# A change to a kernel

A Trainium2 kernel in Tile. Each change is traced through the code before it is run; then its result is given, and at the end why.

## The inputs

From the reference program:

~~~python
D_MODEL = 1024
BATCH = 1
SEQ = 256
DEPTH = 2
CTX_LEN = 256
GRID_W = 64
N_MOD = 9
EPS = 1e-6
FFN_RESIDUAL = 0.5
D_FF = 2816
HEAD_DIM = 64
ROPE_PAIRS = HEAD_DIM // 4
ROPE_THETA = 10000.0
BLOCK = 128
A_HEADS = 8
A_KV = 2
WINDOW = 128
B_HEADS = 8
B_KV = 2
C_HEADS = 4
C_HEAD_DIM = 128
C_CONV = 5
MLSTM_CHUNK = 64
F_BIAS_LO = 3.0
F_BIAS_HI = 6.0
A_WIDTH = A_HEADS * HEAD_DIM
A_KV_WIDTH = A_KV * HEAD_DIM
B_WIDTH = B_HEADS * HEAD_DIM
B_KV_WIDTH = B_KV * HEAD_DIM
C_WIDTH = C_HEADS * C_HEAD_DIM
BRANCH_WIDTH = 512
N_BRANCH = 3
IN_SIZES = (A_WIDTH, A_KV_WIDTH, A_KV_WIDTH, B_WIDTH, B_KV_WIDTH, B_KV_WIDTH, C_WIDTH, C_WIDTH, C_WIDTH, C_WIDTH, 4 * C_HEADS, N_BRANCH * D_MODEL)
IN_WIDTH = sum(IN_SIZES)
kernel_name = 'hybrid_diffusion_trunk'
_drawn_inputs = setup_inputs
def setup_inputs(seed: int = 0) -> dict:
    key = jax.random.key(seed)
    ks = jax.random.split(key, 20)
    f32 = jnp.float32
    def nrm(k, shape, scale):
        return jax.random.normal(k, shape, f32) * scale
    L = DEPTH
    i_bias = nrm(ks[15], (L, 2, C_HEADS), 0.1)
    f_bias = jnp.linspace(F_BIAS_LO, F_BIAS_HI, C_HEADS, dtype=f32) + nrm(ks[16], (L, 2, C_HEADS), 0.1)
    return {
        'x': nrm(ks[0], (BATCH, SEQ, D_MODEL), 1.0),
        'c': nrm(ks[1], (BATCH, D_MODEL), 1.0),
        'ctx': nrm(ks[2], (BATCH, CTX_LEN, D_MODEL), 1.0),
        'c_ctx': nrm(ks[3], (D_MODEL,), 1.0),
        'w_ada': nrm(ks[4], (L, D_MODEL, N_MOD * D_MODEL), 0.5 * D_MODEL ** -0.5),
        'b_ada': nrm(ks[5], (L, N_MOD * D_MODEL), 0.01),
        'norm_g': 1.0 + nrm(ks[6], (L, 6, D_MODEL), 0.02),
        'ffn_w_gate': nrm(ks[7], (L, 2, D_MODEL, D_FF), D_MODEL ** -0.5),
        'ffn_w_up': nrm(ks[8], (L, 2, D_MODEL, D_FF), D_MODEL ** -0.5),
        'ffn_w_down': nrm(ks[9], (L, 2, D_FF, D_MODEL), D_FF ** -0.5),
        'w_in': nrm(ks[10], (L, D_MODEL, IN_WIDTH), D_MODEL ** -0.5),
        'attn_sink': nrm(ks[11], (L, A_HEADS), 0.5),
        'qk_norm_g': 1.0 + nrm(ks[12], (L, 2, HEAD_DIM), 0.02),
        'conv_w': nrm(ks[13], (L, C_CONV, 2 * C_WIDTH), C_CONV ** -0.5),
        'conv_b': nrm(ks[14], (L, 2 * C_WIDTH), 0.01),
        'mlstm_gate_b': jnp.stack([i_bias, f_bias], axis=2).reshape(L, 4 * C_HEADS),
        'mlstm_norm_g': 1.0 + nrm(ks[17], (L, C_WIDTH), 0.02),
        'w_branch': nrm(ks[18], (L, N_BRANCH, BRANCH_WIDTH, D_MODEL), BRANCH_WIDTH ** -0.5),
        'w_out': nrm(ks[19], (L, D_MODEL, D_MODEL), D_MODEL ** -0.5),
    }
def setup_inputs(seed=0):
    import zlib
    import numpy as np
    out = dict(_drawn_inputs(seed))
    spreads = {}
    factors = {'norm_g': 3.604,
     'attn_sink': 8.0,
     'qk_norm_g': 8.0,
     'conv_b': 50.845,
     'mlstm_norm_g': 7.449}
    for name, (base, spread) in spreads.items():
        noise = np.random.default_rng([zlib.crc32(name.encode()), seed]).standard_normal(out[name].shape)
        drawn = base * np.exp(spread * noise) if base else spread * noise
        out[name] = __import__('jax').numpy.asarray(drawn.astype(out[name].dtype))
    for name, factor in factors.items():
        out[name] = (out[name] * factor).astype(out[name].dtype)
    return out
~~~

## The kernel

This version passes the check below. Parts that the changes do not touch are left out, as marked.

~~~python
import math
from contextlib import ExitStack, nullcontext
import numpy as np
import concourse.bass as bass
import concourse.tile as tile
from concourse import mybir
from concourse._compat import with_exitstack
F32 = mybir.dt.float32
F32R = mybir.dt.float32r
BF16 = mybir.dt.bfloat16
I32 = mybir.dt.int32
AF = mybir.ActivationFunctionType
ALU = mybir.AluOpType
AX = mybir.AxisListType
P = 128
D = 1024
NK = 8
T = 512
DFF = 2816
NF = 22
FF_PARTS = (8, 7, 7)
EPS = 1e-6
NEG = -1.0e30
ATT_SCALE = 0.125
M_SCALE = 128.0 ** -0.5
RSQRT_SEED = 1597463007.0 - 2.0 ** 30 - 2.0 ** 22
C_QA, C_KA, C_VA, C_QB, C_KB, C_VB, C_QM, C_KM, C_VM, C_OM, C_GM, C_GL = (
    0, 512, 640, 768, 1280, 1408, 1536, 2048, 2560, 3072, 3584, 3600)
FWD_BLK = {2: 0, 3: 1, 0: 2, 1: 3}
BWD_BLK = {3: 0, 2: 1, 1: 2, 0: 3}
SEQ_TB = ({b: t for t, b in FWD_BLK.items()}, {b: t for t, b in BWD_BLK.items()})
BLK = (FWD_BLK, BWD_BLK)
PAIRS = [(i, j) for i in range(4) for j in range(i + 1)]
PAIR_IX = {p: n for n, p in enumerate(PAIRS)}
N_SLOT = 13
SLOT = 2064
URGENT = 400
N_RAW = 4
N_HI = 5
LA_DMA = 3
N_T512 = 8
ATT_LAG = 2
TURN = 2
FIRST = 5
AT = 3
QC = 1
VA, VB = 1, 2
VL = 1, 1, 2
PUT = 5
AX_ = 3
QB = 4
LA_CVT = 2
LA_END = 1
class Builder:
    def __init__(self, ctx, tc, a):
        self.tc, self.nc, self.a = tc, tc.nc, a
        pool = lambda name, bufs, **kw: ctx.enter_context(tc.tile_pool(name=name, bufs=bufs, **kw))
        self.cp = pool("const", 1)
        self.lp = pool("layer", 1)
        self.sp = pool("slots", N_SLOT)
        self.wp = pool("weights", N_HI)
        self.tp = pool("tmp", 2)
        self.dp = pool("spill", 1, space=bass.MemoryType.DRAM)
        self.pp = pool("psum", 8, space=bass.MemoryType.PSUM)
        self.L = {}
        self.Gt = {}
        self.uid = 0
        self.flip = 0
    def nm(self, s):
        self.uid += 1
        return f"{s}_{self.uid}"
    def psum(self):
        return self.pp.tile([P, 512], F32, tag="ps", name=self.nm("ps"))
    def slot(self, shape, dt=F32):
        return self.sp.tile(shape, dt, tag="slot", name=self.nm("slot"))
    def t512(self, shape=None, dt=F32):
        return self.tp.tile(shape or [P, 512], dt, tag="t512", name=self.nm("t5"), bufs=N_T512)
    def t1024(self, shape=None):
        return self.tp.tile(shape or [P, 1024], F32, tag="t1024", name=self.nm("t10"), bufs=4)
    def t1024r(self, shape):
        return self.tp.tile(shape, F32R, tag="t1024", name=self.nm("t10"), bufs=4)
    def small(self, n=8):
        return self.tp.tile([P, n], F32, tag="small", name=self.nm("sm"), bufs=16)
    def wide(self):
        return self.tp.tile([P, 32], F32, tag="wide", name=self.nm("wd"), bufs=3)
    def unit_src(self, key):
        a, kind = self.a, key[0]
        if kind == "ada":
            _, l, m, k = key
            return a["w_ada"][l, k * P:(k + 1) * P, m * D:(m + 1) * D], (D,), False
        if kind == "ada0":
            _, h, k = key
            src = a["w_ada"][0, k * P:(k + 2) * P, 0:2 * D].rearrange("(q p) (m h c) -> p q m h c", p=P, m=2, h=2)
            return src[:, :, :, h, :], (2, 2, 512), False
        if kind == "gu":
            _, l, i, f, w = key
            return a["w_gu"][l, i, f, w], (NK, P), True
        if kind == "down":
            _, l, i, n, fs = key
            f0, nf = fs[0], len(fs)
            src = a["w_down"][l, i, f0 * P:(f0 + nf) * P, n * 512:(n + 1) * 512]
            return src.rearrange("(f p) c -> p f c", p=P), (nf, 512), True
        if kind == "tok":
            _, l, name, ks, n = key
            src = a["w_" + name][l, ks[0] * P:(ks[-1] + 1) * P, :]
            return src.rearrange("(k p) c -> p k c", p=P), (len(ks), n), True
        if kind == "fm":
            _, l, j = key
            return a["w_fm"][l, j], (NK, P), True
        if kind == "br":
            _, l, n, jp = key
            return a["w_br"][l, n, jp], (4, 256), True
        if kind == "out":
            _, l, n, ks = key
            src = a["w_out"][l, ks[0] * P:(ks[-1] + 1) * P, n * 512:(n + 1) * 512]
            return src.rearrange("(k p) c -> p k c", p=P), (len(ks), 512), True
        raise KeyError(key)
    def dma_unit(self, key):
        src, shape, split = self.unit_src(key)
        n = int(np.prod(shape))
        if key[0] == "ada0":
            raw = self.slot([P, *shape])
            for q in range(2):
                self.nc.sync.dma_start(raw[:, q], src[:, q])
            return raw, shape, split
        raw = self.wp.tile([P, n], F32, tag="raw", name=self.nm("raw"), bufs=N_RAW)
        dst = raw if len(shape) == 1 else raw.rearrange("p (a b) -> p a b", a=shape[0])
        self.nc.sync.dma_start(dst, src)
        return raw, shape, split
    def cvt_unit(self, st):
        raw, shape, split = st
        if not split:
            return raw
        n = int(np.prod(shape))
        hi = self.wp.tile([P, n], F32R, tag="hi", name=self.nm("hi"))
        lo = self.wp.tile([P, n], F32R, tag="lo", name=self.nm("lo"))
        self.nc.scalar.activation(out=hi, in_=raw, func=AF.Copy)
        self.nc.vector.tensor_tensor(out=lo, in0=raw, in1=hi.bitcast(F32), op=ALU.subtract)
        v = lambda t: t.rearrange("p (a b) -> p a b", a=shape[0])
        return v(hi), v(lo)
    def run_tasks(self, tasks):
        keys = [k for t in tasks for k in t[0]]
        raws, ready = {}, {}
        nd = ncv = pos = 0
        for ks, fn, *rest in tasks:
            use = pos + len(ks)
            want = min(len(keys), use + (rest[0] if rest else LA_CVT))
            while ncv < want:
                while nd <= ncv:
                    raws[nd] = self.dma_unit(keys[nd])
                    nd += 1
                ready[ncv] = self.cvt_unit(raws.pop(ncv))
                ncv += 1
            while nd < min(len(keys), ncv + LA_DMA):
                raws[nd] = self.dma_unit(keys[nd])
                nd += 1
            fn([ready.pop(i) for i in range(pos, use)])
            pos = use
    def split(self, hi, lo, src):
        self.nc.scalar.activation(out=hi, in_=src, func=AF.Copy)
        self.nc.vector.tensor_tensor(out=lo, in0=src, in1=hi.bitcast(F32), op=ALU.subtract)
    def mm3(self, out, lh, ll, rh, rl, start, stop, **kw):
        mm = self.nc.tensor.matmul
        mm(out, lh, rh, start=start, stop=False, **kw)
        mm(out, lh, rl, start=False, stop=False, **kw)
        mm(out, ll, rh, start=False, stop=stop, **kw)
    def copy(self, out, in_):
        self.flip ^= 1
        if self.flip:
            self.nc.scalar.activation(out=out, in_=in_, func=AF.Copy)
        else:
            self.nc.vector.tensor_copy(out, in_)
# ... lines 173 to 179 left out
        for _ in range(3):
# ... lines 181 to 187 left out
    def consts(self):
        nc, a, cp = self.nc, self.a, self.cp
        def load(name, shape, src):
            t = cp.tile(shape, F32, name=name)
            nc.scalar.dma_start(t, src)
            return t
        self.sc = load("sc", [P, NK, 32], a["cT"])
        self.ident = load("ident", [P, P], a["ident"])
        self.X = [self.slot([P, 2, D]) for s in range(2)]
        self.qrow = self.dp.tile([32, P], F32, name="qrow")
        self.spill = [self.dp.tile([P, 2, D], F32, name=f"spill{s}") for s in range(2)]
        nc.scalar.activation(out=self.sc, in_=self.sc, func=AF.Silu)
        self.load_x(0, nc.scalar)
        self.ada_consts(0)
    def load_x(self, s, eng):
        eng.dma_start(self.X[s], self.a[("x", "ctx")[s]].rearrange("(b p) d -> p b d", p=P))
    def more_consts(self):
        nc, a, cp = self.nc, self.a, self.cp
        def load(name, shape, src):
            t = cp.tile(shape, F32, name=name)
            nc.sync.dma_start(t, src)
            return t
        self.anti = load("anti", [P, P], a["anti"])
        mask = self.t512([P, 2, P])
        nc.sync.dma_start(mask, a["mask"])
        self.cos = load("cos", [P, 2, 64], a["cos"])
        self.sin = load("sin", [P, 2, 64], a["sin"])
        self.ones = cp.tile([P, 1], F32, name="ones")
        nc.vector.memset(self.ones, 1.0)
        self.identr = cp.tile([P, P], F32R, name="identr")
        nc.vector.tensor_copy(self.identr, self.ident)
        self.maskr = cp.tile([P, 3, P], F32R, name="maskr")
# ... lines 220 to 222 left out
    def load_layer(self, name, shape, src, bufs=1):
        t = self.lp.tile(shape, F32, tag=name, name=self.nm(name), bufs=bufs)
        self.nc.scalar.dma_start(t, src)
        return t
    def ada_consts(self, l):
        lp = self.lp
        self.L[l] = dict(
            ngT=self.load_layer("ngT", [P, 6, NK], self.a["ngT"][l], 2),
            bT=self.load_layer("bT", [P, 18, 4], self.a["bT"][l], 2),
            modT=lp.tile([P, 18, 4, 2], F32, tag="modT", name=self.nm("modT"), bufs=2),
            A=lp.tile([P, 3, NK, 2], F32, tag="Amod", name=self.nm("Amod"), bufs=2),
            G=[self.dp.tile([2, D], F32, name=f"gate{l}{k}") for k in range(3)])
    def mixer_consts(self, l):
        nc, a, lp = self.nc, self.a, self.lp
        load = self.load_layer
        self.gqk = load("gqk", [P, 2, 64], a["gqk"][l].partition_broadcast(P))
        self.nsink = load("nsink", [P, 8], a["sink"][l].partition_broadcast(P))
        self.sink = load("sinkr", [P, 8], a["sink"][l].partition_broadcast(P))
        self.gateb = load("gateb", [P, 16], a["gateb"][l].partition_broadcast(P))
        self.mgT = load("mgT", [P, 4], a["mgT"][l])
        self.convw = load("convw", [P, 8, 5], a["convw"][l])
        self.convb = load("convb", [P, 8], a["convb"][l])
# ... lines 245 to 248 left out
        for w in range(2):
            cg = lp.tile([P, 2, 64], F32, tag=f"cosg{w}", name=self.nm("cosg"))
            sg = lp.tile([P, 2, 64], F32, tag=f"sing{w}", name=self.nm("sing"))
# ... lines 252 to 259 left out
    def ada_first(self, h):
        nc, v = self.nc, self.nc.vector
        st = {}
        def mk(k):
            def fn(units):
                if k == 0:
                    st["ps"] = self.psum()
                ps = st["ps"]
                for q in range(2):
                    for m in range(2):
                        r = 64 * q + 32 * m
                        nc.tensor.matmul(ps[r:r + 32, :], self.sc[:, k + q, :], units[0][:, q, m, :],
                                         start=(k == 0), stop=(k == NK - 2), skip_group_check=True)
                if k < NK - 2:
                    return
                src = self.ada_turn(self.ada_row(ps)).rearrange("p (i q m r) -> p q m i r", i=4, q=2, m=2)
                M = self.L[0]
                halves = lambda t: t[:, 0:4].rearrange("p (m h) i -> p h m i", h=2)[:, h]
                for s in range(2):
                    o = halves(M["modT"][:, :, :, s])
                    v.tensor_tensor(out=o, in0=src[:, 0, :, :, s], in1=halves(M["bT"]), op=ALU.add)
                    v.tensor_tensor(out=o, in0=src[:, 1, :, :, s], in1=o, op=ALU.add)
                    v.scalar_tensor_tensor(out=M["A"][:, 0, 4 * h:4 * h + 4, s], in0=M["modT"][:, 2 + h, :, s], scalar=1.0,
                                           in1=M["ngT"][:, 0, 4 * h:4 * h + 4], op0=ALU.add, op1=ALU.mult)
            return fn
        return [([("ada0", h, k)], mk(k), 0 if h else LA_CVT) for k in range(0, NK, 2)]
    def ada_tasks(self, l, ms):
        nc, v = self.nc, self.nc.vector
        out, due = [], []
        def block(m):
            st = {}
            def product(k):
                def fn(units):
                    if k == 0 and l not in self.L:
                        self.ada_consts(l)
                    if k == 0:
                        st["acc"] = [self.t1024() for _ in range(2)]
                    for s in range(2):
                        c, acc = self.sc[:, k, s:s + 1], st["acc"][s]
                        if k == 0:
                            v.tensor_scalar(out=acc, in0=units[0], scalar1=c, scalar2=None, op0=ALU.mult)
                        else:
                            v.scalar_tensor_tensor(out=acc, in0=units[0], scalar=c, in1=acc, op0=ALU.mult, op1=ALU.add)
                return fn
            def reduce(_):
                ps = st["ps"] = self.psum()
                for j in range(2):
                    for s in range(2):
                        r = 64 * j + 32 * s
                        nc.tensor.matmul(ps[r:r + 32, :], self.ones.to_broadcast([P, 32]),
                                         st["acc"][s][:, j * 512:(j + 1) * 512], start=True, stop=True)
                if m % 3 == 2:
                    self.ada_gate(l, m // 3, ps)
                else:
                    st["row"] = self.ada_row(ps)
            def put(_):
                if m % 3 < 2:
                    src = self.ada_turn(st["row"]).rearrange("p (i j s r) -> p j i s r", i=4, j=2, s=2)
                    self.ada_put(l, m, src[:, :, :, :, 0])
# ... lines 319 to 327 left out
    def ada_row(self, ps):
        row = self.t512()
        self.copy(row, ps)
        return row
    def ada_turn(self, row):
        pt = self.psum()
        for i in range(4):
            self.nc.tensor.transpose(pt[:, i * P:(i + 1) * P], row[:, i * P:(i + 1) * P], self.ident)
        return pt
    def ada_put(self, l, m, src):
        v = self.nc.vector
        M = self.L[l]
# ... lines 340 to 342 left out
        if m % 3 == 1:
            k = m // 3
            A = M["A"][:, k].rearrange("p (c i) s -> p c i s", c=2)
# ... lines 346 to 363 left out
    def gate_task(self, l, k, streams):
        def fn(_):
            G = self.slot([P, 2, D])
            for s in streams:
                self.nc.scalar.dma_start(G[:, s, :], self.L[l]["G"][k][s].partition_broadcast(P))
                self.Gt[s] = G[:, s, :]
        return [([], fn)]
# ... lines 371 to 384 left out
    def prenorm(self, l, k, s, st, c2s=range(4)):
        nc = self.nc
        M = self.L[l]
# ... lines 388 to 413 left out
    def y_half(self, st, tb, n):
        s = tb // 2
        Y = st.setdefault("Y", {})
        if s not in Y:
            Y[s] = self.slot([P, 2, D])
        return Y[s][:, tb % 2, n * 512:(n + 1) * 512]
    def post_evac(self, st, ps, tb, n, add):
        y = self.y_half(st, tb, n)
        if add:
            self.nc.vector.tensor_tensor(out=y, in0=ps, in1=y, op=ALU.add)
        else:
            self.copy(y, ps)
    def post(self, st, ps, tbs, n, add):
        for tb in tbs:
            self.post_evac(st, ps[tb], tb, n, add)
    def closing(self, st, streams, add, keys, mm, done, turn):
        ds = {}
        ga, gb = ([0, 1], [2, 3]) if len(streams) > 1 else ([0], [1])
        def post(tbs, n, last):
            with self.urgent():
                if add:
                    for tb in tbs:
                        self.post_evac(st, ds[tb, n], tb, n, add)
                self.post_half(st, tbs, n, last, None if add else ds)
                if last:
                    self.post_finish(st, tbs)
                    done(tbs)
        def run(tbs, n, i, u):
            for tb in tbs:
                if (tb, n) not in ds:
                    ds[tb, n] = self.psum()
                mm(ds[tb, n], tb, i, u)
        def one(tbs, i):
            def fn(units):
                if i == nu - TURN and tbs is gb and len(streams) > 1:
                    turn()
                run(tbs, 0, i, units[0])
                if i == nu - 1:
                    post(tbs, 0, tbs is gb)
                    if tbs is gb and len(streams) == 1:
                        turn()
            return ([keys[0][i]], fn)
        def both(units):
            for g in (ga, gb):
                for i, u in enumerate(units):
                    run(g, 1, i, u)
                post(g, 1, g is ga)
# ... lines 461 to 464 left out
    def urgent(self, yes=True):
        return self.tc.high_priority(offset=URGENT) if yes else nullcontext()
    def post_half(self, st, tbs, n, last, ds):
        nc = self.nc
        key = f"ss{tbs[0]}"
        if key not in st:
            st[key] = self.tp.tile([P, 2, 2], F32, tag="pss", name=self.nm("pss"), bufs=3)
        src = [ds[tb, n] if ds else self.y_half(st, tb, n) for tb in tbs]
        for q in range(len(tbs)):
            nc.scalar.activation(out=self.t512(), in_=src[q], func=AF.Square, accum_out=st[key][:, n, q:q + 1])
        for q, tb in enumerate(tbs):
            nc.vector.tensor_tensor(out=self.y_half(st, tb, n), in0=src[q], in1=self.Gt[tb // 2][:, n * 512:(n + 1) * 512],
                                    op=ALU.mult)
    def post_finish(self, st, tbs):
        v = self.nc.vector
        m = len(tbs)
        sq, ss = self.small(), st[f"ss{tbs[0]}"]
        v.tensor_tensor(out=sq[:, :m], in0=ss[:, 0, :m], in1=ss[:, 1, :m], op=ALU.add)
        r = self.rsqrt(sq[:, :m], m, 1.0 / D)
        for q, tb in enumerate(tbs):
            x = self.X[tb // 2][:, tb % 2, :]
            v.scalar_tensor_tensor(out=x, in0=st["Y"][tb // 2][:, tb % 2, :], scalar=r[:, q:q + 1], in1=x,
                                   op0=ALU.mult, op1=ALU.add)
    def ffn_tasks(self, l, i, k, streams, st, pre, done, turn, halves=None, rest=None):
        nc = self.nc
        W = 256 * len(streams)
# ... lines 491 to 493 left out
        for part, nf in enumerate(FF_PARTS):
            hs = {}
            final = part == len(FF_PARTS) - 1
            def open_hidden(hs):
                if "hi" not in hs:
                    hs["hi"] = [self.slot([P, 4, W], F32R) for _ in range(2)]
                    hs["lo"] = [self.slot([P, 4, W], F32R) for _ in range(2)]
            def mms(ps, u, a, b, kks=range(NK), start=True, **kw):
                for kk in kks:
                    hh, hl = st["hi"][kk // 4][:, kk % 4, a:b], st["lo"][kk // 4][:, kk % 4, a:b]
                    self.mm3(ps[:, a:b], u[0][:, kk, :], u[1][:, kk, :], hh, hl, start and kk == 0, kk == NK - 1, **kw)
            def act(hs, f, w, ps):
                if w == 0:
                    hs["sg"] = self.t512()
                    nc.scalar.activation(out=hs["sg"][:, :W], in_=ps[:, :W], func=AF.Silu)
                    return
                hid = hs.pop("sg")
                nc.vector.tensor_tensor(out=hid[:, :W], in0=ps[:, :W], in1=hid[:, :W], op=ALU.mult)
                self.split(hs["hi"][f // 4][:, f % 4, :], hs["lo"][f // 4][:, f % 4, :], hid[:, :W])
            def gu(f, w, hs=hs):
                def fn(units):
                    open_hidden(hs)
                    ps = self.psum()
                    mms(ps, units[0], 0, W)
                    act(hs, f, w, ps)
                return fn
            def early(units, hs=hs):
                open_hidden(hs)
                pss = [self.psum() for _ in units]
                for s in streams:
                    if s:
                        pre(s)
                    for n, u in enumerate(units):
                        mms(pss[n], u, 256 * s, 256 * s + 256)
                for n in range(len(units)):
                    act(hs, n // 2, n % 2, pss[n])
            def early_half(h, s, n, hs=hs):
                def fn(units):
                    if s == n == h == 0:
                        open_hidden(hs)
                        hs["early"] = []
                    if n == 0:
                        pre(s, range(2 * h, 2 * h + 2))
                    if s == h == 0:
                        hs["early"].append((units[0], self.psum()))
                    u, ps = hs["early"][n]
                    mms(ps, u, 256 * s, 256 * s + 256, range(4 * h, 4 * h + 4), s == 0, skip_group_check=True)
                    if h == s == 1:
                        act(hs, n // 2, n % 2, ps)
# ... lines 543 to 561 left out
                def mm(ps, tb, ui, u, hs=hs, groups=groups, nf=nf):
                    o = (tb - tbs[0]) * P
                    for x, f in enumerate(groups[ui]):
                        lh, ll = hs["hi"][f // 4][:, f % 4, o:o + P], hs["lo"][f // 4][:, f % 4, o:o + P]
                        self.mm3(ps, lh, ll, u[0][:, x, :], u[1][:, x, :], f == 0, f == nf - 1)
                out += self.closing(st, streams, part > 0, keys, mm, done, turn)
                continue
            for n in range(2):
                ds = {}
                def down(fs, part=part, nf=nf, n=n, hs=hs, ds=ds):
                    def fn(units):
                        u = units[0]
                        if fs[0] == 0:
                            ds["ps"] = {tb: self.psum() for tb in tbs}
                        for tb in tbs:
                            o = (tb - tbs[0]) * P
                            for x, f in enumerate(fs):
                                lh, ll = hs["hi"][f // 4][:, f % 4, o:o + P], hs["lo"][f // 4][:, f % 4, o:o + P]
                                self.mm3(ds["ps"][tb], lh, ll, u[0][:, x, :], u[1][:, x, :], f == 0, f == nf - 1)
                        if fs[-1] == nf - 1:
                            self.post(st, ds["ps"], tbs, n, part > 0)
# ... lines 583 to 586 left out
        return out
    def tok_tasks(self, l, name, n, kper, tbs, ms, evac):
        ds = {}
        out = []
        ngroups = NK // kper
        def mk(gi):
            ks = tuple(range(gi * kper, (gi + 1) * kper))
            def fn(units, only=None, later=None):
                u = units[0]
                for tb in only or tbs:
                    if gi == 0:
                        ds[tb] = self.psum()
                    for x, k in enumerate(ks):
                        lh = ms["hi"][k // 4][:, k % 4, tb * P:(tb + 1) * P]
                        ll = ms["lo"][k // 4][:, k % 4, tb * P:(tb + 1) * P]
                        self.mm3(ds[tb][:, :n], lh, ll, u[0][:, x, :], u[1][:, x, :], k == 0, k == NK - 1)
                    if gi == ngroups - 1:
                        if later is None:
                            evac(tb, ds[tb][:, :n])
                        else:
                            later.append((evac, tb, ds[tb][:, :n]))
            return ([("tok", l, name, ks, n)], fn)
        return [mk(g) for g in range(ngroups)]
    def by_stream(self, tasks, pre):
        def fn(units):
            later = []
            for u, (_, t) in zip(units, tasks):
                t([u], [0, 1], later)
            pre(1)
            for evac, tb, ps in later:
                evac(tb, ps)
            for u, (_, t) in zip(units, tasks):
                t([u], [2, 3])
        return [([k for ks, _ in tasks for k in ks], fn)]
    def rope(self, dst, src, nh, tb, cos, sin, out=None):
        v = self.nc.vector
        t = self.t512()[:, :nh * 64]
        cb = cos[:, tb, :].unsqueeze(1).to_broadcast([P, nh, 64])
        h3 = lambda x: x.rearrange("p (h d) -> p h d", d=64)
        v.tensor_tensor(out=h3(t), in0=h3(src), in1=cb, op=ALU.mult)
        h5 = lambda x: x.rearrange("p (h x w r) -> p h x w r", x=2, w=2, r=16)
        sq = sin[:, tb, :].rearrange("p (x w r) -> p x w r", x=2, w=2)
        for w in range(2):
            sb = sq[:, :, w, :].unsqueeze(1).to_broadcast([P, nh, 2, 16])
            v.tensor_tensor(out=h5(dst)[:, :, :, w, :], in0=h5(src)[:, :, :, 1 - w, :], in1=sb, op=ALU.mult)
        v.tensor_tensor(out=dst if out is None else out, in0=dst, in1=t, op=ALU.add)
# ... lines 633 to 649 left out
    def times_g(self, dst, src, nh, w):
        g = self.gqk[:, w, :].unsqueeze(1).to_broadcast([P, nh, 64])
        h3 = lambda x: x.rearrange("p (h d) -> p h d", d=64)
        self.nc.vector.tensor_tensor(out=h3(dst), in0=h3(src), in1=g, op=ALU.mult)
    def q_cols(self, Q, q, tb):
        nc = self.nc
        pt = self.psum()
        for c in range(4):
            nc.tensor.transpose(pt[:, c * P:(c + 1) * P], q[:, c * P:(c + 1) * P], self.ident)
        v = pt.rearrange("p (c t) -> p c t", c=4)
        sl = slice(tb * P, (tb + 1) * P)
        for s in range(2):
            a, b = slice(64 * s, 64 * s + 64), slice(64 - 64 * s, 128 - 64 * s)
            nc.scalar.activation(out=Q[s][a, :, sl], in_=v[a], func=AF.Copy)
            nc.vector.tensor_tensor(out=Q[s][b, :, sl], in0=v[a], in1=Q[s][a, :, sl].bitcast(F32), op=ALU.subtract)
    def k_rows(self, R):
        nc = self.nc
        raw = R["kraw"]
# ... lines 668 to 686 left out
    def k_cols(self, R):
# ... lines 688 to 690 left out
        for x in range(2):
            K = self.slot([P, 4, T], F32R)
# ... lines 693 to 702 left out
    def mixer_tasks(self, l, need_ctx, ms, pre, done, turn):
        nc = self.nc
        st = {}
        qs = [0, 1] if need_ctx else [0]
        qtb = [2 * s + b for s in qs for b in range(2)]
        W = 256 * len(qs)
        out = [([], lambda _: self.mixer_consts(l))]
        R = {}
        def kk(tb, ps):
            if "kraw" not in R:
                R["kraw"] = self.t1024([P, 4, 256])
            self.copy(R["kraw"][:, tb, :], ps)
        def vv(tb, ps):
            if "gm" not in R:
                R["gm"] = self.lp.tile([P, 4, 16], F32, tag="gm", name=self.nm("gm"))
                R["V"] = self.slot([P, 4, 4, P], F32R)
            v = ps[:, 0:256].rearrange("p (h d) -> p h d", h=4)
            self.split(R["V"][:, tb, :, 0:64], R["V"][:, tb, :, 64:128], v)
            self.copy(R["gm"][:, tb, :], ps[:, 256:272])
        def qq(x):
            def f(tb, ps):
                if f"qr{x}" not in R:
                    R[f"qr{x}"] = self.slot([P, 4, T])
                    if x:
                        R["qss"] = self.lp.tile([P, 4, 8], F32, tag="qss", name=self.nm("qss"))
                self.q_rows(R[f"qr{x}"][:, tb, :], ps, tb, x, R["qss"][:, tb, :] if x else None)
            return f
        def qcols(x):
            def fn(_):
                R[f"q{x}"] = [self.slot([P, 4, T], F32R) for _ in range(2)]
                if x == 1:
                    n = 8 * len(qtb)
                    r = self.rsqrt(R["qss"].rearrange("p b h -> p (b h)")[:, :n], n, 1.0 / 64)
                    R["qsc"] = self.lp.tile([P, 2, 32], F32, tag="qsc", name=self.nm("qsc"))
                    for q, f in enumerate((ATT_SCALE, -ATT_SCALE)):
                        nc.vector.tensor_scalar(out=R["qsc"][:, q, :n], in0=r, scalar1=f, scalar2=None, op0=ALU.mult)
                for tb in qtb:
                    self.q_cols(R[f"q{x}"], R[f"qr{x}"][:, tb, :], tb)
                R.pop(f"qr{x}")
            return [([], fn)]
        def spill(_):
            for s in qs:
                nc.sync.dma_start(self.spill[s], self.X[s])
            self.X = [None, None]
        def unspill(_):
            for s in qs:
                self.X[s] = self.slot([P, 2, D])
                nc.sync.dma_start(self.X[s], self.spill[s])
        def vm(tb, ps):
            if "vm" not in R:
                R["vm"] = self.slot([P, 4, 4, 129])
                nc.vector.memset(R["vm"][:, :, :, 128:129], 1.0)
            self.copy(R["vm"][:, tb, :, 0:128], ps.rearrange("p (h d) -> p h d", h=4))
        def om(tb, ps):
            g = self.t512()
            nc.scalar.activation(out=g, in_=ps, func=AF.Sigmoid)
            R.setdefault("yr", {})[tb] = self.mlstm_readout(R, tb, g)
        def put_y2(_):
            for tb in qtb:
                self.put_y(R, tb, R["yr"].pop(tb))
        one = lambda f: [([], lambda _: f(R))]
        vt = self.tok_tasks(l, "vvg", 272, 2, range(4), ms, vv)
        qa = self.tok_tasks(l, "qa", 512, 2, qtb, ms, qq(0))
        qb = self.tok_tasks(l, "qb", 512, 2, qtb, ms, qq(1))
        conv = [self.conv_task(l, c, ms, R, need_ctx) for c in range(8)]
        mrg = [self.merge_tasks(l, n, ms, R, qs) for n in range(3)]
        att = self.attn_steps(qtb, R)
        gates = self.mgate_steps(R)
        kk_ = self.tok_tasks(l, "kk", 256, 4, range(4), ms, kk)
        vm_ = self.tok_tasks(l, "vm", 512, 2, range(4), ms, vm)
        if need_ctx:
            out += self.by_stream(qa + vt[:1], pre)
        else:
            out += qa + qb[:QB] + [([], lambda _: pre(1))] + vt[:1]
            qb = qb[QB:]
        out += kk_ + [([], spill)] + one(self.k_rows) + vt[1:]
        nv, va, vb = (0, VA, VB) if need_ctx else VL
        out += vm_[:nv] + one(self.k_cols) + qcols(0) + qb[:QC]
        qb = qb[QC:]
        side = gates[:1] + qb[:1] + gates[1:2] + qb[1:] + vm_[nv:va] + gates[2:] + vm_[va:vb] + qcols(1) + vm_[vb:]
        na = 4 * len(qtb)
        out += weave(att[:na], side) + weave(att[na:], conv)
        out += self.silu_task(R, need_ctx)
        mem = self.mlstm_steps(R, qs)
        out += mem[:1] + self.split_y(R, 0, W) + weave(mrg[0], mem[1:])
        out += self.tok_tasks(l, "om", 512, 2, qtb, ms, om)
        out += self.split_y(R, 1, W)
        out += mrg[1][:3] + [([], put_y2)] + mrg[1][3:]
        out += mrg[2]
        out += self.gate_task(l, 1, qs) + [([], unspill)]
        groups = [(2 * g, 2 * g + 1) for g in range(4)]
        keys = [[("out", l, n, ks) for ks in groups] for n in range(2)]
        def mm(ps, tb, ui, u):
            for x, k in enumerate(groups[ui]):
                lh = R["uhi"][k // 4][:, k % 4, tb * P:(tb + 1) * P]
                ll = R["ulo"][k // 4][:, k % 4, tb * P:(tb + 1) * P]
                self.mm3(ps, lh, ll, u[0][:, x, :], u[1][:, x, :], k == 0, k == NK - 1)
        return out + self.closing(st, qs, False, keys, mm, done, turn)
    def conv_task(self, l, c, ms, R, need_ctx):
        nc = self.nc
        W = 512 if (need_ctx or c >= 4) else 256
        def fn(units):
            u = units[0]
            if f"cv{c // 4}" not in R:
                R[f"cv{c // 4}"] = self.slot([P, 4, T])
            ps = self.psum()
            for k in range(NK):
                self.mm3(ps[:, :W], u[0][:, k, :], u[1][:, k, :], ms["hi"][k // 4][:, k % 4, :W],
                         ms["lo"][k // 4][:, k % 4, :W], k == 0, k == NK - 1)
            o = R[f"cv{c // 4}"][:, c % 4, :W].rearrange("p (s t) -> p s t", t=256)
            x = ps[:, :W].rearrange("p (s t) -> p s t", t=256)
            nc.scalar.activation(out=o, in_=x, func=AF.Identity, scale=self.convw[:, c, 2:3], bias=self.convb[:, c:c + 1])
            for d in (-2, -1, 1, 2):
                a, b = max(0, -d), 256 - max(0, d)
                nc.vector.scalar_tensor_tensor(out=o[:, :, a:b], in0=x[:, :, a + d:b + d], scalar=self.convw[:, c, 2 + d:3 + d],
                                               in1=o[:, :, a:b], op0=ALU.mult, op1=ALU.add)
        return ([("fm", l, c)], fn)
    def silu_task(self, R, need_ctx):
        nc = self.nc
        def fn(_):
            for g in range(2):
                W = 512 if (need_ctx or g == 1) else 256
                for h in range(2):
                    t = R[f"cv{g}"][:, 2 * h:2 * h + 2, :W]
                    nc.scalar.activation(out=t, in_=t, func=AF.Silu)
        return [([], fn)]
    def put_y(self, R, tb, y):
        nc = self.nc
        if "yh2" not in R:
            R["yh2"] = self.slot([P, 4, T], F32R)
            R["yl2"] = self.slot([P, 4, T], F32R)
        pt = self.psum()
        for c in range(4):
            nc.tensor.transpose(pt[:, c * P:(c + 1) * P], y[:, c * P:(c + 1) * P], self.ident)
# ... lines 837 to 841 left out
    def attn_steps(self, qtb, R):
# ... lines 843 to 845 left out
        def score(i):
# ... lines 847 to 852 left out
            K, Q = R["K"][x], R[f"q{x}"][s]
# ... lines 854 to 907 left out
        def pv(i):
# ... lines 909 to 912 left out
            O = blk[x, tb]["O"]
            hi, lo = ET.pop(i)
            o = O[:, p * 256:(p + 1) * 256]
            for kb in range(nkb):
                V = R["V"][:, kb if tb < 2 else kb + 2, 2 * x + s, :]
# ... lines 918 to 932 left out
        steps = []
        def mk(i):
            def fn(_):
                if i < n:
                    score(i)
                if 0 <= i - ATT_LAG < n:
                    trans(i - ATT_LAG)
                if 0 <= i - ATT_LAG - 1 < n:
                    pv(i - ATT_LAG - 1)
            return ([], fn)
# ... lines 943 to 945 left out
    def mgate_steps(self, R):
# ... lines 947 to 970 left out
        def rows(_):
            gz = R["gz"]
            RW = self.slot([8, 4, 512])
# ... lines 974 to 987 left out
            KR = self.slot([8, 14, P])
# ... lines 989 to 998 left out
        def cols(_):
# ... lines 1000 to 1004 left out
            Z = self.lp.tile([P, 18, 8], F32, tag="Z", name=self.nm("Z"))
# ... lines 1006 to 1008 left out
            ZN = self.lp.tile([P, 18, 8], F32, tag="ZN", name=self.nm("ZN"))
            v.tensor_copy(ZN[:, :, 0:4], Z[:, :, 0:4])
            v.tensor_copy(ZN[:, :, 4:8], ps2[:, :144].rearrange("p (q r) -> p q r", r=8)[:, :, 4:8])
            em = self.lp.tile([P, 4, 8], F32, tag="em", name=self.nm("em"))
# ... lines 1013 to 1020 left out
    def small3(self, shape, tag):
        return self.lp.tile(shape, F32, tag="s3" + tag, name=self.nm("s3"))
    def mlstm_steps(self, R, qs):
        nc, v = self.nc, self.nc.vector
        def load(_):
            R["qb"] = []
            src = self.qrow.rearrange("(b d h) t -> h b d t", b=4, d=2)
            for g in range(2):
                R["qb"].append(self.slot([P, 2, 4, 2, P]))
                for h in range(2):
                    nc.scalar.dma_start(R["qb"][g][:, h], src[2 * g + h].partition_broadcast(P))
        items = [(s, h) for h in range(4) for s in qs]
        ctxs = {}
        def jset(dr, tb):
            b = BLK[dr]
            return [j for j in (2, 3, 0, 1) if b[j] <= b[tb]]
        def scores(i):
            s, h = items[i]
            C = ctxs[i] = {}
# ... lines 1040 to 1065 left out
        def nums(i):
            s, h = items[i]
            C = ctxs.pop(i)
# ... lines 1069 to 1088 left out
        n = len(items)
        def mk(i):
            def fn(_):
                if i < n:
                    scores(i)
                if i >= 1:
                    nums(i - 1)
            return ([], fn)
        return [([], load)] + [mk(i) for i in range(n + 1)]
    def mlstm_readout(self, R, tb, gate):
        nc, v = self.nc, self.nc.vector
        hm = R["cv0"][:, :, tb * P:(tb + 1) * P]
        junk, y = self.t512([P, 4, P]), self.t512()
        ss = self.small()
        nc.scalar.activation(out=junk, in_=hm, func=AF.Square)
        v.tensor_reduce(out=ss[:, :4], in_=junk, axis=AX.X, op=ALU.add)
        r = self.rsqrt(ss[:, :4], 4, 1.0 / P)
        for h in range(4):
            sl = slice(h * P, (h + 1) * P)
            v.scalar_tensor_tensor(out=y[:, sl], in0=hm[:, h, :], scalar=r[:, h:h + 1], in1=gate[:, sl],
                                   op0=ALU.mult, op1=ALU.mult)
        return y
    def split_y(self, R, n, W):
        def fn(_):
            y = R.pop(f"y{n}")
            R[f"yh{n}"] = self.slot([P, 4, T], F32R)
            R[f"yl{n}"] = self.slot([P, 4, T], F32R)
            for h in range(2):
                sl = (slice(None), slice(2 * h, 2 * h + 2), slice(0, W))
                self.split(R[f"yh{n}"][sl], R[f"yl{n}"][sl], y[sl])
        return [([], fn)]
    def merge_tasks(self, l, n, ms, R, qs):
        nc, v = self.nc, self.nc.vector
        W = 256 * len(qs)
        st = {}
        def mk(j):
            def fn(units):
                if n == 0 and j == 0:
                    R["u"] = [self.slot([P, 4, W]) for _ in range(2)]
                if n == 2 and j % 4 == 0:
                    R.setdefault("uhi", []).append(self.slot([P, 4, W], F32R))
                    R.setdefault("ulo", []).append(self.slot([P, 4, W], F32R))
                gu = units[0]
                if j % 2 == 0:
                    st["br"] = units[1]
                bu = st["br"]
                pg = self.psum()
                for k in range(NK):
                    self.mm3(pg[:, :W], gu[0][:, k, :], gu[1][:, k, :], ms["hi"][k // 4][:, k % 4, :W],
                             ms["lo"][k // 4][:, k % 4, :W], k == 0, k == NK - 1)
                pz = self.psum()
                c0 = (j % 2) * P
                for k in range(4):
                    self.mm3(pz[:, :W], bu[0][:, k, c0:c0 + P], bu[1][:, k, c0:c0 + P], R[f"yh{n}"][:, k, :W],
                             R[f"yl{n}"][:, k, :W], k == 0, k == 3)
                g = self.t512()[:, :W]
                nc.scalar.activation(out=g, in_=pg[:, :W], func=AF.Sigmoid)
                u = R["u"][j // 4][:, j % 4, :]
                if n == 0:
                    v.tensor_tensor(out=u, in0=pz[:, :W], in1=g, op=ALU.mult)
                else:
                    v.tensor_tensor(out=g, in0=pz[:, :W], in1=g, op=ALU.mult)
                    v.tensor_tensor(out=u, in0=u, in1=g, op=ALU.add)
                if n == 2:
                    self.split(R["uhi"][j // 4][:, j % 4, :], R["ulo"][j // 4][:, j % 4, :], u)
            keys = [("fm", l, 8 + 8 * n + j)]
            if j % 2 == 0:
                keys.append(("br", l, n, j // 2))
            return (keys, fn)
        return [mk(j) for j in range(8)]
def weave(a, b, head=0, tail=0):
    n = len(a) - head - tail
    out, q = list(a[:head]), 0
    for i, t in enumerate(a[head:head + n]):
        out.append(t)
        want = (i + 1) * len(b) // n
        out += b[q:want]
        q = want
    return out + a[head + n:]
@with_exitstack
def kernel_body(ctx: ExitStack, tc: tile.TileContext, a: dict, out: bass.AP):
    B = Builder(ctx, tc, a)
# ... lines 1171 to 1175 left out
    states = [{} for _ in subs]
    def pre(n):
        return lambda s, c2s=range(4): B.prenorm(subs[n][1], subs[n][2], s, states[n], c2s)
    def done(n):
        def go(tbs):
            if n < 5:
                B.prenorm_stat(tbs, states[n + 1])
                return
            for tb in tbs:
                nc.sync.dma_start(out[tb * P:(tb + 1) * P, :], B.X[0][:, tb, :])
        return go
    def turn(n):
        return (lambda: pre(n + 1)(0)) if n < 5 else (lambda: None)
    B.consts()
    first = B.ada_first(0), B.ada_first(1)
    stat = lambda s: B.prenorm_stat([2 * s, 2 * s + 1], states[0])
    def rest(_):
        stat(1)
        B.more_consts()
    tasks = first[0][:1] + [([], lambda _: stat(0))] + first[0][1:AX_]
    tasks += [([], lambda _: B.load_x(1, nc.sync))] + first[0][AX_:]
    for n, (kind, l, k) in enumerate(subs):
        if kind == "mix":
            tasks += B.mixer_tasks(l, l == 0, states[n], pre(n), done(n), turn(n))
            continue
        sub = B.ffn_tasks(l, k // 2, k, streams(n), states[n], pre(n), done(n), turn(n), first[1] if n == 0 else None, rest)
        head = 4 if n else 4 + 1 + 3 * FIRST + len(first[1])
        side = []
# ... lines 1204 to 1209 left out
_OUT_SHAPE = (256, 1024)
# ... lines 1211 to 1225 left out
    gu = np.stack([f["ffn_w_gate"], f["ffn_w_up"]], axis=2)
# ... lines 1227 to 1238 left out
    fm = np.concatenate([w[:, :, C_QM:C_QM + 1024], w[:, :, C_GL:C_GL + 3072]], axis=2)
# ... lines 1240 to 1263 left out
def kernel(**inputs):
# ... lines 1265 to 1269 left out
    for name, v in arrs.items():
        arrays[f"in_{name}_dram"] = v
        args[name] = nc.dram_tensor(f"in_{name}_dram", v.shape, mybir.dt.from_np(v.dtype), kind="ExternalInput").ap()
    out = nc.dram_tensor("out_0_dram", _OUT_SHAPE, F32, kind="ExternalOutput").ap()
# ... lines 1274 to 1278 left out
~~~

## The check

Each version is built for the chip and then run in the instruction-level simulator with its race detector on. The run must end, and the outputs must be finite and agree with the reference within bounds. A version can fail by a data race, a semaphore race, a deadlock, NaN or inf, wrong values, a read of memory that it has not written, or a refusal by the build. The simulator fills memory that was never written with NaN and refuses most reads of bytes that still belong to an earlier tile. Tile gives a tile its slot at its first write; tiles of one tag take their slots in the order in which the code first writes them, while other ready work may be reordered; a deadlock over slots is found when the kernel is built.

## Change 1, to the kernel above

~~~diff
--- before.py
+++ after.py
@@ -32,7 +32,7 @@
 BLK = (FWD_BLK, BWD_BLK)
 PAIRS = [(i, j) for i in range(4) for j in range(i + 1)]
 PAIR_IX = {p: n for n, p in enumerate(PAIRS)}
-N_SLOT = 13
+N_SLOT = 9
 SLOT = 2064
 URGENT = 400
 N_RAW = 4
~~~

### Trace

1. The diff has one hunk: `N_SLOT = 13` becomes `N_SLOT = 9`. It reaches `self.sp = pool("slots", N_SLOT)`, so tag "slot" has nine buffers. `SLOT`, the PSUM pool, the other tags, shapes and indices are unchanged.

2. Space: the largest printed slot tile is `[P, 4, 4, 129]` in F32, which is 2064 words or 8256 bytes per partition. The pool falls from 13 × 8256 = 107328 bytes to 74304 bytes. Usage shrinks, so no space refusal arises.

3. Which printed tiles take the tag? `self.X = [self.slot([P, 2, D]) for s in range(2)]` takes two. `y_half` takes one per stream, and `gate_task` takes one. `open_hidden` takes four: `hs["hi"] = [self.slot([P, 4, W], F32R) for _ in range(2)]` and the same for `lo`. The mixer adds V, K (2), q0 (2), q1 (2), vm, cv0, cv1, u and more.

4. Are the normed operands `st["hi"]` and `st["lo"]` in the tag too? Their allocation is in `prenorm`, which is partly left out. `mms` indexes `st["hi"][kk // 4][:, kk % 4, a:b]` for kk in 0..7 and columns up to 512. That is two hi and two lo arrays of 4 × 512 words, 8192 bytes each and 32768 bytes in all. They are matmul operands, so they must be in SBUF.

5. Could they fit elsewhere in the passing version? The Trainium skill's SBUF page gives about 208 KiB usable per partition. Slots take 107328. Raw is 4 × 4096 = 16384. Hi and lo weights are 5 × 4096 = 20480 each. `t512` is 8 × 2048 = 16384 and `t1024` is 4 × 4096 = 16384. The sum is 197440, leaving about 15,400 before const and layer tiles. A further 32768 bytes do not fit, and `t512` and `t1024` buffers are too small for an 8192-byte array. The four arrays are therefore slot tiles in all likelihood; the sum forces it unless the arrays were split across smaller tags.

6. Demand in the first FFN, both streams, W = 512. X0 and X1 are held: they are loaded at the start and `post_finish` both reads and writes `x = self.X[tb // 2][:, tb % 2, :]` at the end of the last part. Total 2. The normed arrays add 4, total 6. They cannot go early, because every gate and up product of parts 1 and 2 reads them through `mms`.

7. Part 0 has nf = 8. At f = 0, `act` with w = 1 calls `self.split(hs["hi"][f // 4]..., hs["lo"][f // 4]...)`, giving first writes to hi[0] and lo[0]: total 8. At f = 1 to 3 the same tiles are used. At f = 4, hi[1] takes the ninth buffer. The next instruction writes lo[1], which needs a tenth.

8. Can anything be released before that write? hi[0] and lo[0] are read by the `down` tasks, for n = 0 and again for n = 1. In each, the chain runs over f = 0..7 and includes lo[1] before it closes. These reads of the whole pass sit after the gate and up tasks. The n = 1 pass reads hi[0] after the n = 0 pass has read lo[1]. The normed arrays wait for parts 1 and 2, and X waits for the closing. So lo[1] waits for a release that itself follows lo[1].

9. Do the `ada0` raw slots matter? They are consumed before or during part 0 by `ada_first`; while held they only raise the demand. Their release does not help, since the ten tiles above exclude them.

10. Could Tile reorder around this? Tiles of one tag are first written in code order. Reordering ready work does not create a buffer when the ten holders are mutually live. Later, Y adds two: 2 + 4 + 4 + 2 = 12.

11. Mixer check, independent of X: at `qcols(1)` during the first attention half, V 1, K 2, q0 2, qr1 1 and q1 2 make 8, plus the four normed arrays that `mrg` still reads makes 12. This exceeds nine as well. Whether `score` adds to it is in left-out lines and is not needed.

12. Weighing: no operand or value changes, and the slot waits order reuse, so stale reads, races and wrong values have no source. The one fault is a demand of at least ten concurrently live tiles against nine buffers, met first at lo[1] in part 0 of the first FFN. The forecast is a slot deadlock found at build. The residual doubt is only the unseen allocation in `prenorm`.

Verdict before the run: it deadlocks (chance of passing: 2 in 100).

### Result

The version deadlocked.

~~~text
DeadlockException: Deadlock detected!
Tile s3_2499_14590 (needed by I-14591, InstMemset from kernel.py::966) is waiting for a slot of tag 's3gz' of pool 'layer' (bufs=1); all of that tag's slots are held by s3_644_3912.
Tile gqk_2365_13882 (needed by I-13883, InstDMACopy from kernel.py::225) is waiting for a slot of tag 'gqk' of pool 'layer' (bufs=1); all of that tag's slots are held by gqk_528_3229.
Tile nsink_2366_13884 (needed by I-13885, InstDMACopy from kernel.py::225) is waiting for a slot of tag 'nsink' of pool 'layer' (bufs=1); all of that tag's slots are held by nsink_529_3231.
Tile sinkr_2367_13886 (needed by I-13887, InstDMACopy from kernel.py::225) is waiting for a slot of tag 'sinkr' of pool 'layer' (bufs=1); all of that tag's slots are held by sinkr_530_3233.
Tile gateb_2368_13888 (needed by I-13889, InstDMACopy from kernel.py::225) is waiting for a slot of tag 'gateb' of pool 'layer' (bufs=1); all of that tag's slots are held by gateb_531_3235.
Tile mgT_2369_13890 (needed by I-13891, InstDMACopy from kernel.py::225) is waiting for a slot of tag 'mgT' of pool 'layer' (bufs=1); all of that tag's slots are held by mgT_532_3237.
Tile convw_2370_13892 (needed by I-13893, InstDMACopy from kernel.py::225) is waiting for a slot of tag 'convw' of pool 'layer' (bufs=1); all of that tag's slots are held by convw_533_3239.
Tile convb_2371_13894 (needed by I-13895, InstDMACopy from kernel.py::225) is waiting for a slot of tag 'convb' of pool 'layer' (bufs=1); all of that tag's slots are held by convb_534_3241.
Tile slot_214_1395 (needed by I-1467, InstTensorTensor from kernel.py::161) is waiting for a slot of tag 'slot' of pool 'slots' (bufs=9); all of that tag's slots are held by slot_184_1226, slot_185_1229, slot_1_79, slot_212_1393, slot_2_80, slot_38_190, slot_39_191, slot_40_192, slot_41_193.
[cut]
~~~

## Why change 1 failed

Another version passed the same check. Against the failing version (the hunks that bear on the fault; 8 others are left out):

~~~diff
--- before.py
+++ after.py
@@ -32,7 +32,7 @@
 BLK = (FWD_BLK, BWD_BLK)
 PAIRS = [(i, j) for i in range(4) for j in range(i + 1)]
 PAIR_IX = {p: n for n, p in enumerate(PAIRS)}
-N_SLOT = 9
+N_SLOT = 13
 SLOT = 2064
 URGENT = 400
 N_RAW = 4
~~~

`N_SLOT = 9` leaves nine buffers for tag `slot`, and the message shows all nine held while `slot_214_1395` waits for its first write. The rule is Tile's: a tile gets a buffer at its first write, and the buffer returns only after every access to its holder.

The waiting instruction, I-1467, is an `InstTensorTensor` at `kernel.py::161`. Counting back from the printed line markers, that is the second line of `split`, which writes `lo`. `open_hidden` makes `hi[0]`, `hi[1]`, `lo[0]`, `lo[1]` in that order. A distance of two from holder `slot_212_1393` therefore likely makes 212 `hi[0]` and 214 `lo[0]`.

The other eight holders are `slot_1` and `slot_2` (likely X), four tiles made together (`slot_38` to `slot_41`, likely the normed operands), and `slot_184` and `slot_185` (likely the two Y tiles of part 0). Then 2 + 4 + 2 + 1 = 9.

`hi[0]` is freed only after products that also read `lo[0]`, while X, the normed tiles and the Y tiles wait for later work, so nothing frees a buffer for the tenth tile. The `layer` waits listed above it are likely consequences.

The repair's `N_SLOT = 13` restores the four buffers and cures the wait. In the passing kernel those same lines were protected by the thirteen buffers.

On a chip. The build stops while the instructions are being ordered, so no program exists and nothing reaches a chip.

The trace in hindsight. Step 6 and the verdict hold: long-lived X and normed tiles plus a hidden split that needs one buffer more.

Step 7's count for part 0 stands, but step 12 is false at "met first at lo[1] in part 0". If 214 were `lo[1]`, then 211 and 213 would be `hi[0]` and `lo[0]`, and neither is among the holders. The ninth is likely `hi[0]` and the wait is at `lo[0]`, with two buffers held by `slot_184` and `slot_185`.

Step 8 is where the trace went wrong, at "lo[1] waits for a release that itself follows lo[1]". The n = 0 and n = 1 `down` chains accumulate in separate PSUM tiles, so the products of both over f = 0..3 can run before `lo[1]` is written. That frees `hi[0]` and `lo[0]`, and part 0 likely completes with nine buffers. Steps 9 and 10 rest on the same error.

Steps 4 to 6 inferred the normed tiles from left-out `prenorm`; the four consecutive holders support that.

The numbers point to part 1 of the first FFN. Between 1395 and I-1467 there is room for the 48 products of one `gu` pair, but not for the at least 96 that `early_half` issues before its first split in part 0. The gap from 1226 to 1229 fits the two copies into the first Y tile. Since `prenorm` and the task order are left out, this stays an inference. Step 11's mixer shortage was not run; the passing version, with thirteen, does not have it.

To carry over. When a change cuts the buffer count of a shared Tile tag, count the tiles whose last read cannot run before the next first write, including prefetched or accumulating tiles. A hi/lo pair that is consumed together needs both buffers before either can be freed.
